# A change to a kernel

A Trainium2 kernel in raw Bass. Each change is traced through the code before it is run; then its result is given, and at the end why.

## The inputs

From the reference program:

~~~python
D_MODEL = 1024
BATCH = 1
SEQ = 256
DEPTH = 2
HEAD_DIM = 64
SWA_Q_HEADS = 8
SWA_KV_HEADS = 2
SWA_G = SWA_Q_HEADS // SWA_KV_HEADS
DSA_Q_HEADS = 8
DSA_KV_HEADS = 1
DSA_G = DSA_Q_HEADS // DSA_KV_HEADS
IDX_HEADS = 8
IDX_DIM = 32
TOPK_MAX = 256
WINDOW = 128
BLOCK = 128
ROPE_THETA = 10000.0
PLE_DIM = 256
MIX_WIDTH = (SWA_Q_HEADS + DSA_Q_HEADS) * HEAD_DIM
D_FF = -(-(8 * D_MODEL) // (3 * 256)) * 256
DN_ALPHA = (2 * DEPTH) ** 0.25
DN_BETA = (8 * DEPTH) ** -0.25
LN_EPS = 1e-5
NEG = -1e30
IN_SIZES = (SWA_Q_HEADS * HEAD_DIM, SWA_KV_HEADS * HEAD_DIM, SWA_KV_HEADS * HEAD_DIM,
            DSA_Q_HEADS * HEAD_DIM, DSA_KV_HEADS * HEAD_DIM, DSA_KV_HEADS * HEAD_DIM,
            IDX_HEADS * IDX_DIM, IDX_DIM, IDX_HEADS)
IN_COLS = sum(IN_SIZES)
MEM_LEN = 256
MLA_HEADS = 8
MLA_NOPE = 64
MLA_ROPE = 32
MLA_V = 64
MLA_Q_RANK = 384
MLA_KV_RANK = 256
ROPE_BASE = 10000.0
NSA_HEADS = 8
NSA_KV_HEADS = 2
NSA_GROUP = NSA_HEADS // NSA_KV_HEADS
NSA_DH = 64
def setup_inputs(seed=0):
    out = dict(first_inputs(seed))
    for name, value in second_inputs(seed + 1).items():
        if name != "x":
            out[name + "_2"] = value
    return out
def setup_inputs(seed=0):
    import zlib
    import numpy as np
    out = dict(_drawn_inputs(seed))
    spreads = {}
    factors = {'attn_sinks': 8.0,
     'idx_k_g': 7.342,
     'idx_k_b': 8.0,
     'ln_in_g_2': 2.711,
     'ln_mem_g_2': 8.0,
     'ln_mem_b_2': 5.586,
     'mla_cq_g_2': 8.0,
     'mla_ckv_g_2': 8.0,
     'nsa_pe_k_2': 8.0,
     'nsa_w1_k_2': 3.11,
     'nsa_b1_k_2': 8.0,
     'nsa_w2_k_2': 3.294,
     'nsa_pe_v_2': 8.0,
     'nsa_b1_v_2': 8.0,
     'ffn_conv_b_2': 6.466}
    for name, (base, spread) in spreads.items():
        noise = np.random.default_rng([zlib.crc32(name.encode()), seed]).standard_normal(out[name].shape)
        drawn = base * np.exp(spread * noise) if base else spread * noise
        out[name] = __import__('jax').numpy.asarray(drawn.astype(out[name].dtype))
    for name, factor in factors.items():
        out[name] = (out[name] * factor).astype(out[name].dtype)
    return out
~~~

## The kernel

This version passes the check below. Parts that the changes do not touch are left out, as marked.

~~~python
from contextlib import ExitStack
import math
import numpy as np
import concourse.bass as bass
from concourse import mybir
F32 = mybir.dt.float32
F32R = mybir.dt.float32r
I32 = mybir.dt.int32
ALU = mybir.AluOpType
ACT = mybir.ActivationFunctionType
AX = mybir.AxisListType
P = 128
S = 256
NT = S // P
D = 1024
KD = D // P
L = 2
TC = 256
FF = 2816
FS = FF // TC
H = 8
DH = 64
LN_EPS = 1e-5
RMS_EPS = 1e-6
ALPHA = (2 * L) ** 0.25
MASKED = -1e31
NEG = -1e30
TAKEN = -3e38
TOPK = min(256, S // 4)
LOWEST = -3.4e38
QA, KA, VA, QB, KB, VB, QI, KI, WI, IN1 = 0, 512, 640, 768, 1280, 1344, 1408, 1664, 1696, 1704
IN1_GROUPS = ((KB, IN1), (QB, KB), (QA, 512), (512, QB))
CQ, CKV, KR, NQ, KC, KSL, VSL, KWN, VWN, GL, IN2 = 0, 384, 640, 672, 1184, 1440, 1568, 1696, 1824, 1952, 1976
IN2_GROUPS = ((0, 512), (512, 1024), (1024, 1536), (1536, IN2))
QR, KVR = 384, 256
XR = 2 * NT
NC = 15
MD = 96
KVW = 160
SLOTS1 = (1, 2, 3, 5, 7, 9)
# ... lines 41 to 48 stand in the diff
LAG_STEP = 6
NL = 5
NW = 3
SWA, DSA, SLC, WIN, MLA = "swa", "dsa", "slc", "win", "mla"
def constants():
    i = np.arange(P)[:, None]
    j = np.arange(S)[None, :]
    diag = (j - P) > i
    causal = np.where(diag, MASKED, 0.0)
    band = np.where(diag | ((j < P) & (j <= i)), MASKED, 0.0)
    slope = 2.0 ** -np.arange(1, H + 1)
    dist = P + i - j
    alibi = np.where(dist[:, None, :] < 0, MASKED, -slope[None, :, None] * dist[:, None, :] * DH ** 0.5)
    t = np.arange(NT)[None, :, None, None] * P + i[:, :, None, None]
    end = np.arange(NC + 1)[None, None, None, :] * 16 + 31
    ok = (end <= t) & (end < NC * 16 + 31)
    cmp = np.where(ok, -slope[None, None, :, None] * (t - end), NEG)
    valid = (np.arange(NT)[None, :] * P + i >= 31).astype(np.float64)
    inv = (10000.0 ** -(np.arange(32) / 32)).astype(np.float32)
    ang = (np.arange(S, dtype=np.float32)[:, None] * inv[None, ::2]).astype(np.float32)
    ang = ang.reshape(NT, P, 16).transpose(1, 0, 2).reshape(P, NT * 16)
    out = {
        "ident": np.eye(P), "causal": causal, "band": band, "alibi": alibi.reshape(P, H * S),
        "cmpbias": cmp.reshape(P, NT * H * (NC + 1)), "valid": valid,
        "inv": np.broadcast_to(inv, (P, 32)), "mcos": np.cos(ang), "msin": np.sin(ang),
    }
    return {k: np.ascontiguousarray(v, dtype=np.float32) for k, v in out.items()}
def down_steps(s):
    if s == FS:
        return [FS - 2, FS - 1]
    return [s - 1] if 1 <= s < LAG_STEP else [s - 2] if s > LAG_STEP else []
def plan_tiles(w):
    tiles = []
    geo = {}
    def rows(a):
        return a.rearrange("(k p) n -> p k n", p=P)
    def by_groups(block, name, l, a, groups):
        q = 0
        for g, (c0, c1) in enumerate(groups):
            pieces = 2 if c1 - c0 > TC else 1
            kt = KD // pieces
            for piece in range(pieces):
                key = (block, name, l, q)
                tiles.append((key, a[:, piece * kt:(piece + 1) * kt, c0:c1]))
                geo[key] = (g, piece * kt, piece == pieces - 1)
                q += 1
    halves = ((0, 512), (512, 1024))
    def ffn(block, l, gate, up, down):
        def gu(s):
            tiles.append(((block, "g", l, s), gate[:, :, s * TC:(s + 1) * TC]))
            tiles.append(((block, "u", l, s), up[:, :, s * TC:(s + 1) * TC]))
        def d(s):
            tiles.append(((block, "d", l, s), down[:, 2 * s:2 * s + 2, :]))
        for s in range(FS + 1):
            if s < FS:
                gu(s)
            for j in down_steps(s):
                d(j)
    def memory_tile(n):
        lm, k = n // 16, n // 2 % 8
        tiles.append(((2, "kv", lm, k), rows(w["xa_wkv_2"][lm])[:, :, k * TC:(k + 1) * TC]))
    def memory_tiles(block, l):
        for n in range(FIRST_HALF[block, l], FIRST_HALF[block, l] + len(SLOTS1), 2):
            memory_tile(n)
    for l in range(L):
        tiles.append(((1, "pp", l, 0), rows(w["w_pp"][l])))
        by_groups(1, "in", l, rows(w["w_in"][l]), IN1_GROUPS)
        memory_tiles(1, l)
# ... lines 117 to 121 left out
    for l in range(L):
# ... lines 123 to 131 left out
        for k in range(4):
            tiles.append(((2, "xq", l, k), rows(w["xa_wq_2"][l])[:, :, k * TC:(k + 1) * TC]))
        by_groups(2, "xo", l, rows(w["xa_wo_2"][l]), halves)
        if FFN_HALF[l] is not None:
# ... lines 136 to 149 left out
def plan_between(ti):
    behind = {(2, "in", 0, 2): BORDER_HALF}
    for l in range(L):
        behind[(2, "xq", l, 1)] = XQ_HALF[l]
        if FFN_HALF[l] is not None:
# ... lines 155 to 157 left out
    both = [(q, t) for q in range(head, n - tail) for t in range(NT)]
    return ([(q, t) for t in range(NT) for q in range(head)] + both +
            [(q, t) for t in range(NT) for q in range(n - tail, n)])
def plan_units():
# ... lines 162 to 166 left out
    chunk0, m = [], 0
    for _, _, _, t in units:
        for _ in range(2):
            chunk0.append(m)
            m += t + 1
    chunk0.append(m)
    return units, chunk0
# ... lines 174 to 177 left out
def build(nc, w, c, out):
# ... lines 179 to 209 left out
    slots = {1: SLOTS1, 2: SLOTS2}
    units, chunk0 = plan_units()
    def memory_slot(block, l, step):
        if step not in slots[block]:
            return None
        return FIRST_HALF[block, l] + slots[block].index(step)
# ... lines 216 to 220 left out
    with ExitStack() as ctx:
# ... lines 222 to 242 left out
        pt = sb("pt", [4, 512])
# ... lines 244 to 294 left out
        psa = ctx.enter_context(nc.psum_tensor("psa", [P, 4, 512], F32))
# ... lines 296 to 347 left out
        pt_done = sem("pt_done")
        pt_ready = sem("pt_ready")
        pv_done = sem("pv_done")
# ... lines 351 to 384 left out
        cmp_turned = sem("cmp_turned")
        cmp_pT = sem("cmp_pT")
# ... lines 387 to 416 left out
        ptok = pt[:, 0, :].rearrange("p (t d) -> p t d", t=NT)
        pT = [cblocks[:, 2048:2560].rearrange("p (k s) -> p k s", k=2), r3[:, 0:512].rearrange("p (k s) -> p k s", k=2)]
        between_stage = pt[:, 3, :].rearrange("p (b c) -> p b c", b=2)
        stage = [r1[:, 3584:4096].rearrange("p (b c) -> p b c", b=2), gb[:, 1, 512:1024].rearrange("p (b c) -> p b c", b=2)]
# ... lines 421 to 438 left out
        cx = pt[:, 1:3, :].rearrange("p a b -> p (a b)").rearrange("p (q s) -> p q s", q=4)
# ... lines 440 to 454 left out
        def place(buf, i):
# ... lines 456 to 458 left out
        def tile_flat(buf, i):
            ap = tiles[i][1]
            return place(buf, i)[:, 0:ap.shape[1] * ap.shape[2]]
# ... lines 462 to 478 left out
        def add_norm(key, g, b, place=gb):
            norms[key] = dict(n=len(norms) - (block_two in norms), g=g, b=b, place=place,
# ... lines 481 to 483 left out
        norms[(2, "mem", 0)] = dict(n=1, place=None)
# ... lines 485 to 518 left out
        kv_halves = nc.dram_tensor("kv_halves", (L * 8 * 2, P, TC), F32, kind="Internal").ap()
# ... lines 520 to 555 left out
        block = ctx.enter_context(nc.Block())
        @block.sync
        def _(sp):
# ... lines 559 to 562 left out
            def load_gb(key):
                x = norms[key]
                if x["place"] is gb2:
                    sp.wait_ge(x_ready, XR * (norms[(1, "1", 1)]["n"] + 1))
                elif x["n"]:
                    sp.wait_ge(x_ready, XR * max(z["n"] + 1 for z in norms.values() if z["place"] is gb and z["n"] < x["n"]))
                sp.dma_start(x["place"][:, 0, :], x["g"].partition_broadcast(P)).then_inc(gb_loaded, 16)
                sp.dma_start(x["place"][:, 1, :], x["b"].partition_broadcast(P)).then_inc(gb_loaded, 16)
            small = [(dst, src, params_loaded) for dst, src in param_dmas]
            small += [(dst, src, consts_loaded) for dst, src in const_dmas]
            for i in load_order:
                key = tiles[i][0]
                if i in gb_before and gb_before[i][0:2] == (2, "1"):
                    lx = gb_before[i][2]
                    sp.wait_ge(pv_done, 2 * (unit0(2, lx) + 6))
# ... lines 578 to 611 left out
                if i >= 3:
                    some = 10 if i < 5 else len(small)
                    for dst, src, arrived in small[0:some]:
                        sp.dma_start(dst, src).then_inc(arrived, 16)
# ... lines 616 to 620 left out
        def _(pe):
# ... lines 622 to 624 left out
            def product(o, lh, ll, rh, rl, first, last):
                pe.matmul(o, lh, rh, start=first, stop=False)
# ... lines 627 to 666 left out
            def by_features(key, bank, ah, al, ready=None):
                wh, wl = take(key)
                kt = wh.shape[1]
                for ch in range(TC // P):
                    for k in range(kt):
                        if ready is not None and ch == 0:
# ... lines 673 to 677 left out
            def by_features_wide(key, bank0, free, ready=None):
                wh, wl = take(key)
                for ch in range(TC // P):
# ... lines 681 to 683 left out
                    for k in range(KD):
                        if ready is not None and ch == 0:
# ... lines 686 to 693 left out
            def by_features_by_token(keys, ready, read, turns):
                views = [bank.rearrange("p (i s) -> p i s", i=2) for bank in (psw[:, b, :] for b in range(4))]
                for i, key in enumerate(keys):
                    pe.wait_ge(hi_ready, rank[ti[key]] + 1)
                    wh = tile_view("hi", ti[key])
                    if i:
                        read()
                    for ch in range(TC // P):
                        for k in range(KD):
                            turns_ready(ready, 0, k)
                            pe.matmul(views[2 * i + ch][:, :, 0:P], wh[:, k, ch * P:(ch + 1) * P],
                                      xboth[:, :, k, 0:P], start=k == 0, stop=False)
                turns()
                for i, key in enumerate(keys):
                    wh, wl = take(key)
                    for ch in range(TC // P):
                        cols = slice(ch * P, (ch + 1) * P)
                        for k in range(KD):
                            turns_ready(ready, 1, k)
                            pe.matmul(views[2 * i + ch][:, :, P:S], wh[:, k, cols], xboth[:, :, k, P:S],
                                      start=False, stop=False)
                            ins = pe.matmul(views[2 * i + ch][:, 0, :], wl[:, k, cols], xhi[:, k, :],
                                            start=False, stop=k == KD - 1)
                    ins.then_inc(tile_done, 1)
            def norm_turns(key, t, src=xtok, staged=None):
                for b in range(2):
                    if staged is not None:
                        pe.wait_ge(kv_staged, staged + b + 1)
                    pe.wait_ge(x_ready, XR * norms[key]["n"] + 2 * t + b + 1)
                    for kk in range(4):
                        k = 4 * b + kk
                        ins = pe.transpose(turned_bank(t, b)[:, kk, :], src[:, t, k * P:(k + 1) * P], ident[:])
                    ins.then_inc(mem_turned if key[1] == "mem" else act_turned, 1)
            def p_turns(l, bank):
                pe.wait_ge(p_loaded, 16 * (l + 1))
                for kk in range(2):
                    for t in range(NT):
                        ins = pe.transpose(psw[:, bank, kk * S + t * P:kk * S + (t + 1) * P],
                                           ptok[:, t, kk * P:(kk + 1) * P], ident[:])
                ins.then_inc(p_turned, 1)
            def memory_half(n, out=psa[:, 3, 0:TC]):
                key, half = (2, "kv", n // 16, n // 2 % 8), n % 2
                pe.wait_ge(*loaded(ti[key]))
                weight, piece = tile_view("raw", ti[key]), slice(half * P, (half + 1) * P)
                for k in range(KD):
                    if key[3] < 4:
                        ins = pe.matmul(out, weight[:, k, piece], memT[:, k, :], start=k == 0, stop=k == KD - 1)
                    else:
                        ins = pe.matmul(out, memT[:, k, piece], weight[:, k, :], start=k == 0, stop=k == KD - 1)
                ins.then_inc(tile_done if half else kv_part, 1)
            def half_in_step(n):
                if n:
                    pe.wait_ge(kv_staged, n)
                memory_half(n)
            def memory_between(n, banks):
                for half in range(2):
                    memory_half(n + half, banks[:, 2 + half, 0:TC])
            def attention(block, l, qT, kT, v, first_values=lambda t: None, filler=lambda step: None):
                first = 2 * unit0(block, l)
                count = 2 * sum(1 for x in units if x[0] == block and x[1] == l)
                for i in range(first, first + count + 3):
                    if i < first + count:
                        u, hf = divmod(i, 2)
                        kind, t = units[u][2:]
                        nk = (t + 1) * P
                        if i >= 2:
                            pe.wait_ge(smax_done, i - 1)
                        for b in range(2):
                            for a in range(2):
                                h = a * 4 + hf * 2 + b
# ... lines 764 to 776 stand in the diff
                        if hf == 0 and kind != WIN:
                            if mix_part(kind, t):
                                pe.wait_ge(mix_ready, mix0(block, l) + mix_part(kind, t))
                            if kind == SLC:
                                first_values(t)
                        pe.wait_ge(pt_ready, chunk0[n + 1])
                        for a in range(2):
                            for kb in range(t + 1):
                                for b in range(2):
                                    q = (b * 2 + a) * (t + 1) + kb
                                    h = a * 4 + hf * 2 + b
                                    m = chunk0[n] + q // 4
                                    ins = pe.matmul(psa[64 * b:64 * b + DH, 2, (h // 2) * P:(h // 2 + 1) * P],
                                                    v(kind, h, kb), pt[:, m % 4, (q % 4) * P:(q % 4 + 1) * P],
                                                    start=kb == 0 and kind not in (SLC, WIN),
# ... lines 792 to 797 stand in the diff
                        kind, t = units[u][2:]
                        pe.wait_ge(prob_ready, n + 1)
                        blk = [(b, a, kb) for b in range(2) for a in range(2) for kb in range(t + 1)]
                        for q, (b, a, kb) in enumerate(blk):
                            h = a * 4 + hf * 2 + b
                            m = chunk0[n] + q // 4
                            if q % 4 == 0 and m >= 2:
                                pe.wait_ge(pt_ready, m - 1)
                            ins = pe.transpose(psa[:, m % 2, (q % 4) * P:(q % 4 + 1) * P],
# ... lines 807 to 814 stand in the diff
                    pe.wait_ge(hid_ready, g + 1)
                    wh, wl = take((block, "d", l, j))
                    col = slice(half * 512, (half + 1) * 512)
                    hh, hl = hidden(j)
                    for kk in range(2):
                        tok = slice(kk * S + t * P, kk * S + (t + 1) * P)
                        ins = product(psa[:, 2 * t + half, :], hh[:, tok], hl[:, tok],
                                      wh[:, kk, col], wl[:, kk, col], j == 0 and kk == 0, j == FS - 1 and kk == 1)
                    return ins
                for s in range(FS):
                    f = f0 + s
                    def gate_free(bank):
                        if s:
                            pe.wait_ge(ffn_summed, 2 * f - 1)
                        else:
                            first_free(bank)
                    def up_free(bank):
                        if s:
                            pe.wait_ge(ffn_summed, 2 * f)
                        else:
                            first_free(bank)
                    if s == 0 and turns is not None:
                        by_features_by_token([(block, "g", l, s), (block, "u", l, s)], norm_key,
                                             lambda: pe.wait_ge(xo_joined, l + 1), turns)
                    else:
                        by_features_wide((block, "g", l, s), 0, gate_free, norm_key if s == 0 else None)
                        by_features_wide((block, "u", l, s), 2, up_free)
                    if s == FS - 1:
                        behind_up()
                    for j in down_steps(s):
                        for t in range(NT):
                            for half in range(2):
                                ins = down(j, t, half)
                        ins.then_inc(tile_done, 1)
                for t in range(NT):
                    for half in range(2):
                        ins = down(FS - 2, t, half)
                    if t == 1:
                        ins.then_inc(tile_done, 1)
                    for half in range(2):
                        ins = down(FS - 1, t, half)
                        ins.then_inc(tile_done if t == 1 and half == 1 else part_done, 1)
            pe.wait_ge(ones_ready, 1)
            pe.wait_ge(gb_loaded, 32)
            for j in range(2):
                for half in range(2):
                    ins = pe.matmul((psa if j == 0 else psw)[:, 2 + half, :], ones[0:1, :],
                                    gb_row[:, j, half * 512:(half + 1) * 512], start=True, stop=True)
                    ins.then_inc(gb_spread, 1)
            pe.wait_ge(ident_loaded, 16)
            p_turns(0, 0)
            norm_turns((1, "in", 0), 0)
            for l in range(L):
                x_in = (1, "in", 0) if l == 0 else (1, "2", l - 1)
                pe.wait_ge(p_ready, l + 1)
                pe.wait_ge(*loaded(ti[(1, "pp", l, 0)]))
                weight = tile_view("raw", ti[(1, "pp", l, 0)])
                for t in range(NT):
                    if t and l:
                        norm_turns(x_in, 0)
                    for half in range(2):
                        for kk in range(2):
                            tok = slice(t * P, (t + 1) * P)
                            col = slice(half * 512, (half + 1) * 512)
                            ins = pe.matmul(psw[:, 2 * t + half, :], pT[l][:, kk, tok], weight[:, kk, col],
                                            start=kk == 0, stop=kk == 1)
                        ins.then_inc(tile_done if t and half else pp_part, 1)
                def head_turns(q):
# ... lines 883 to 959 left out
            for l in range(L):
                x_in = (2, "in", 0) if l == 0 else (2, "3", l - 1)
                if l == 0:
                    memory_half(BORDER_HALF, psw[:, 2, 0:TC])
                norm_turns(x_in, 0)
                def second_turns():
                    if l == 0:
                        memory_half(BORDER_HALF + 1, psw[:, 3, 0:TC])
# ... lines 968 to 989 left out
                for q in range(5):
# ... lines 991 to 996 left out
                    for kk in range(2):
                        for t in range(NT):
                            if q < 2:
                                src = nqp[:, t, (2 * q + kk) * P:(2 * q + kk + 1) * P]
                            elif q == 2:
                                c0 = (KSL, KWN)[kk]
                                src = proj2[:, t, c0:c0 + P]
                            else:
                                src = kdup[:, t, 2 * (q - 3) + kk, :, :].rearrange("p e d -> p (e d)")
                            ins = pe.transpose(psa[:, q % 4, kk * S + t * P:kk * S + (t + 1) * P], src, ident[:])
# ... lines 1007 to 1049 left out
                def compressed(step):
                    if step == 3:
                        pe.wait_ge(cmp_shifted, l + 1)
                    if step == CMP_STEPS[2] + 1:
                        pe.wait_ge(cmp_pT, l + 1)
                    if step == CMP_STEPS[0]:
# ... lines 1056 to 1065 left out
                    if step == CMP_STEPS[1]:
# ... lines 1067 to 1074 left out
                    if step == CMP_STEPS[2]:
                        pe.wait_ge(kv_staged, FIRST_HALF[2, l] + sum(x < CMP_STEPS[2] for x in SLOTS2))
# ... lines 1077 to 1102 left out
                pe.wait_ge(kv_staged, FIRST_HALF[2, l] + len(SLOTS2))
# ... lines 1104 to 1124 left out
                def cross_values(h):
                    pe.wait_ge(xpT_ready, 4 * l + h + 1)
                    for ch in range(2):
                        for m in range(2):
                            f = 2 * h + ch
                            ins = pe.matmul(psa[:, h, ch * S:(ch + 1) * S], xvt[:, m, f * P:(f + 1) * P],
                                            pt[:, h, m * S:(m + 1) * S], start=(m == 0), stop=(m == 1))
# ... lines 1132 to 1139 left out
                cross_values(0)
                cross_turns(2)
                cross_values(1)
                cross_turns(3)
                cross_values(2)
                cross_values(3)
                token_stage(2, "xo", l, 4, (2, "xa", l), 0, 3, lambda g, t: None,
                            {(3, 1): lambda: norm_turns((2, "2", l), 0)})
                if FFN_HALF[l] is not None:
                    memory_between(FFN_HALF[l], psa)
                ffn(2, l, FS * (L + l), (2, "2", l),
                    turns=lambda: norm_turns((2, "2", l), 1, staged=FFN_HALF[l]))
        @block.scalar
        def _(act):
            nxt = [0]
            def split(i):
                act.wait_ge(*loaded(i))
                if i not in extra and hi_room(i):
                    act.wait_ge(tile_done, hi_room(i))
                nc.scalar.activation(tile_flat("hi", i), tile_flat("raw", i), ACT.Copy).then_inc(hi_ready, 1)
            def serve(key):
                while nxt[0] < len(split_order) and hi_room(split_order[nxt[0]]) <= ti[key] + 1:
                    split(split_order[nxt[0]])
                    nxt[0] += 1
            def serve_extra(key):
                while nxt[0] <= rank[ti[key]]:
                    split(split_order[nxt[0]])
                    nxt[0] += 1
            def turned_hi(key, t, hi=xhi):
                for b in range(2):
                    act.wait_ge(act_turned, 4 * turn[key] + 2 * t + b + 1)
                    nc.scalar.activation(hi[:, 4 * b:4 * b + 4, t * P:(t + 1) * P], turned_bank(t, b),
                                         ACT.Copy).then_inc(act_hi, 1)
            def mixed_hi(key):
                for b in range(4):
                    act.wait_ge(act_turned, 4 * turn[key] + b + 1)
                    nc.scalar.activation(xhi[:, 2 * b:2 * b + 2, :], bank2(psa, b), ACT.Copy).then_inc(act_hi, 1)
            def evict(block, name, l, n, head, copy, before={}, behind={}):
                for q, t in passes(n, head, 0):
                    key = (block, name, l, q)
                    g, _, whole = geo[key]
                    if (q, t) in before:
                        before[(q, t)]()
                    if whole:
                        if t == 0:
                            act.wait_ge(part_done, part[(block, name, l, g)])
                        else:
                            act.wait_ge(tile_done, ti[key] + 1)
                        copy(g, t)
                    if t == 1:
                        serve(key)
                    if (q, t) in behind:
                        behind[(q, t)]()
            def around_norm(block, name, l, norm_key, by_features, extra_key, halves=None):
                serve_extra(extra_key)
                serve((block, name, l, 0))
                serve((block, name, l, 1))
                turned_hi(norm_key, 0)
                serve((block, name, l, 2))
                serve((block, name, l, 3))
                if halves is not None:
                    for half in range(2):
                        memory_store(halves + half, between_stage[:, half, :], psa[:, 2 + half, 0:TC])
                if by_features:
                    turned_hi(norm_key, 1)
            def ffn_low(block, l, s, i):
                act.wait_ge(tile_done, ti[(block, "gu"[i], l, s)] + 1)
                nc.scalar.activation(low_part[:, i], psw[:, 2 * i:2 * i + 2, S:2 * S], ACT.Copy).then_inc(low_out, 1)
# ... lines 1208 to 1214 stand in the diff
                    act.wait_ge(kv_part, n // 2 + 1)
# ... lines 1216 to 1221 stand in the diff
                first = 2 * unit0(block, l)
                count = 2 * sum(1 for x in units if x[0] == block and x[1] == l)
                for i in range(first, first + count + 3):
                    if i - 3 >= first and i % 2 == 0:
                        kind, t = units[(i - 3) // 2][2:]
                        if kind != SLC:
                            j = mix_part(kind, t)
                            act.wait_ge(pv_done, i - 2)
# ... lines 1230 to 1235 stand in the diff
                        nk = (t + 1) * P
                        act.wait_ge(smax_done, i + 1)
                        if kind == SWA:
                            hs = esink[:, u % 2, 1, :].rearrange("p (a q) -> p a q", a=2)[:, :, 2 * hf:2 * hf + 2]
                            nc.scalar.activation(hs, esink[:, u % 2, 0, :].rearrange(
                                "p (a q) -> p a q", a=2)[:, :, 2 * hf:2 * hf + 2], ACT.Exp)
                        for b in range(2):
                            for a in range(2):
                                h = a * 4 + hf * 2 + b
                                ins = nc.scalar.activation(soft[:, u % 2, h, 0:nk], soft[:, u % 2, h, 0:nk], ACT.Exp,
# ... lines 1246 to 1263 stand in the diff
                act.dma_start(dst, src).then_inc(angles_loaded, 16)
            for j in range(2):
                for half in range(2):
                    act.wait_ge(gb_spread, 2 * j + half + 1)
                    nc.scalar.activation(gb[:, j, half * 512:(half + 1) * 512], (psa if j == 0 else psw)[:, 2 + half, :],
                                         ACT.Copy).then_inc(gb_ready, 1)
            p_out(0, 0)
            turned_hi((1, "in", 0), 0)
            split(1)
            act.wait_ge(angles_ready, 1)
            nc.scalar.activation(angs[:, 4:6, :], angs[:, 4:6, :], ACT.Sin).then_inc(sines_ready, 1)
            for l in range(L):
                x_in = (1, "in", 0) if l == 0 else (1, "2", l - 1)
                for t in range(NT):
                    for half in range(2):
                        if t and half:
                            act.wait_ge(tile_done, ti[(1, "pp", l, 0)] + 1)
                        else:
                            act.wait_ge(pp_part, 3 * l + 2 * t + half + 1)
                        nc.scalar.activation(ple[:, t, half * 512:(half + 1) * 512], psw[:, 2 * t + half, :],
                                             ACT.Copy).then_inc(pp_ready, 1)
                    if t == 0 and l == 0:
                        split(2)
                        nxt[0] = 2
                    elif t == 0:
                        turned_hi(x_in, 0)
                serve((1, "pp", l, 0))
                def second_tokens():
                    turned_hi(x_in, 1)
                def heads_out(q):
                    act.wait_ge(heads_turned, 8 * l + q + 1)
                    grp = head_groups[q]
                    nb = len(grp)
                    nc.scalar.activation(headT[:, grp[0]:grp[0] + nb, :],
                                         bank2(psa if q < 2 else psw, q % 4)[:, 0:nb, :], ACT.Copy).then_inc(heads_ready, 1)
                def rectified(t):
                    nk = (t + 1) * P
                    act.wait_ge(iscores_done, NT * l + t + 1)
                    if t == 1:
                        act.wait_ge(icomb_done, NT * l + 1)
                    for j in range(4):
                        ins = nc.scalar.activation(relu[:, j:8:4, 0:nk], bank2(psa, j)[:, :, 0:nk], ACT.Relu)
                    ins.then_inc(relu_done, 1)
                def params_out():
                    if l == 0:
                        act.wait_ge(params_turned, 1)
                        for j, n in enumerate(param_rows):
                            ins = nc.scalar.activation(pcol[:, j, 0:n], psa[:, 2 + j // 4, (j % 4) * P:(j % 4) * P + n],
                                                       ACT.Copy)
                        ins.then_inc(params_ready, 1)
                def memory_out():
                    if l == 0:
                        act.wait_ge(params_ready, 1)
                        act.wait_ge(mem_turned, 2 * NT)
                        for k in range(KD):
                            nc.scalar.activation(memT[:, k, :].rearrange("p (t s) -> p t s", t=NT),
                                                 psa[:, k // 4:4:2, (k % 4) * P:(k % 4) * P + P], ACT.Identity,
                                                 bias=pcol[:, 0, mem_row + KD + k:mem_row + KD + k + 1],
                                                 scale=pcol[:, 0, mem_row + k:mem_row + k + 1]).then_inc(mem_ready, 1)
                def first_heads_out():
                    heads_out(0)
                    heads_out(1)
                def proj_out(g, t):
                    c0, c1 = IN1_GROUPS[g]
                    nc.scalar.activation(proj1[:, t, c0:c1], token_bank(g, t)[:, 0:c1 - c0],
                                         ACT.Copy).then_inc(proj_ready, 1)
                evict(1, "in", l, 7, 3, proj_out, {(1, 0): second_tokens},
                      {(2, 1): params_out, (3, 1): memory_out, (4, 1): first_heads_out, (5, 1): lambda: rectified(0)})
# ... lines 1332 to 1357 left out
            for l in range(L):
                x_in = (2, "in", 0) if l == 0 else (2, "3", l - 1)
                if l == 0:
                    memory_store(BORDER_HALF, between_stage[:, 0, :], psw[:, 2, 0:TC])
                    turned_hi(x_in, 0)
                def second_tokens():
                    if l == 0:
                        memory_store(BORDER_HALF + 1, between_stage[:, 1, :], psw[:, 3, 0:TC])
                    turned_hi(x_in, 1)
                def latent_out():
                    for b in range(3):
                        act.wait_ge(c_turned, 3 * l + b + 1)
                        for kk in range(2 if b < 2 else 1):
                            k = 2 * b + kk
                            row = cqg_row(l) + k if k < 3 else ckvg_row(l) + k - 3
                            ins = nc.scalar.activation(ctmp[:, k, :], psa[:, b, kk * S:(kk + 1) * S], ACT.Copy,
                                                       scale=pcol[:, 0, row:row + 1])
                        ins.then_inc(c_v, 1)
                def proj2_out(g, t):
                    c0, c1 = IN2_GROUPS[g]
                    nc.scalar.activation(proj2[:, t, c0:c1], token_bank(g, t)[:, 0:c1 - c0],
                                         ACT.Copy).then_inc(proj2_ready, 1)
# ... lines 1380 to 1382 left out
                for j in range(2):
                    act.wait_ge(tile_done, ti[(2, "uq", l, j)] + 1)
                    nc.scalar.activation(qm[:, :, j * 384:(j + 1) * 384], psw[:, 2 * j:2 * j + 2, 0:384],
                                         ACT.Copy).then_inc(qm_ready, 1)
                    serve((2, "uq", l, j))
                for q in range(5):
                    act.wait_ge(nsa_turned, 5 * l + q + 1)
                    if q < 3:
                        nc.scalar.activation(nsaT[:, 2 * q:2 * q + 2, :], bank2(psa, q), ACT.Copy).then_inc(nsa_ready, 1)
                    else:
                        i = 2 * (q - 3)
                        nc.scalar.activation(cx[0:64, i:i + 2, :], bank2(psa, q % 4)[0:64], ACT.Copy)
                        nc.scalar.activation(cx[64:128, i:i + 2, 0:S - 1], bank2(psa, q % 4)[64:128, :, 1:S],
                                             ACT.Copy).then_inc(nsa_ready, 1)
                act.wait_ge(tile_done, ti[(2, "ukv", l, 0)] + 1)
                for t in range(NT):
                    kv = psw[:, 2 * t:2 * t + 2, :].rearrange("p b (h c) -> p (b h) c", h=4)
                    nc.scalar.activation(kvm[:, t, :, 0:DH], kv[:, :, DH:P], ACT.Copy)
                    ins = nc.scalar.activation(kvm[:, t, :, DH:P], kv[:, :, 0:DH], ACT.Copy)
                ins.then_inc(kvm_ready, 1)
                serve((2, "ukv", l, 0))
                for b in range(4):
                    act.wait_ge(mla_turned, 8 * l + b + 1)
                    nc.scalar.activation(mqT[0:MD, 2 * b:2 * b + 2, :], bank2(psa, b)[0:MD], ACT.Copy).then_inc(mla_ready, 1)
                for i in range(2):
                    act.wait_ge(tile_done, ti[(2, "w1", l, i)] + 1)
                    nc.scalar.activation(hrow[0:2 * NC, i, :], psw[0:2 * NC, 2 + i, 0:P], ACT.Copy).then_inc(cmp_out, 1)
                for b in range(4):
                    act.wait_ge(mla_turned, 8 * l + b + 5)
                    nc.scalar.activation(mkT[0:MD, 2 * b:2 * b + 2, :], bank2(psa, b)[0:MD], ACT.Copy).then_inc(mla_ready, 1)
# ... lines 1413 to 1418 left out
                def compressed(step):
                    if step == CMP_STEPS[1] + 1:
# ... lines 1421 to 1423 left out
                    if step == CMP_STEPS[2]:
                        act.wait_ge(cmp_turned, l + 1)
                        nc.scalar.activation(pcT, psa[:, 3, :].rearrange("p (j q) -> p j q", j=4),
                                             ACT.Copy).then_inc(cmp_pT, 1)
# ... lines 1428 to 1437 left out
                def cross_turned(h):
# ... lines 1439 to 1442 left out
                    nc.scalar.activation(pt[:, h, :], psa[:, h, :], ACT.Copy).then_inc(xpT_ready, 1)
                for h in range(4):
                    act.wait_ge(tile_done, ti[(2, "xq", l, h)] + 1)
                    nc.scalar.activation(xqT[:, 2 * h:2 * h + 2, :], bank2(psw, h), ACT.Copy).then_inc(xq_ready, 1)
# ... lines 1447 to 1456 left out
                for s in range(FS + 1):
                    f = FS * (L + l) + s
                    if s < FS:
# ... lines 1460 to 1479 left out
                        nc.scalar.activation(hidden(s)[0], hidf, ACT.Copy).then_inc(hid_hi, 1)
# ... lines 1481 to 1491 left out
        def _(dve):
# ... lines 1493 to 1507 left out
            def norm(key, x, t, signal=True):
# ... lines 1509 to 1517 left out
                v.scalar_tensor_tensor(out=x[:, t, :], in0=x[:, t, :], scalar=meanvar[:, t, 0:1],
                                       in1=nm["place"][:, 0, :], op0=ALU.subtract, op1=ALU.mult)
# ... lines 1520 to 1522 left out
                for half in range(2):
                    h = slice(half * 512, (half + 1) * 512)
                    ins = v.scalar_tensor_tensor(out=x[:, t, h], in0=x[:, t, h], scalar=rstd[:, t:t + 1],
                                                 in1=nm["place"][:, 1, h], op0=ALU.mult, op1=ALU.add)
# ... lines 1527 to 1554 left out
            def attention(block, l, mask, scale, between=lambda step: None):
                first = 2 * unit0(block, l)
                count = 2 * sum(1 for x in units if x[0] == block and x[1] == l)
                for i in range(first, first + count + 3):
                    if i < first + count:
# ... lines 1560 to 1563 left out
                        if u >= 2:
                            dve.wait_ge(pt_done, chunk0[i - 3])
# ... lines 1566 to 1581 left out
                    if first <= i - 1 < first + count:
# ... lines 1583 to 1597 left out
                    if i < first + count:
                        between(i - first)
                    if i - 3 >= first and i % 2 == 0:
# ... lines 1601 to 1607 left out
                    if i - first in LO_STEPS[block]:
                        serve(memory_key(block, l, LO_STEPS[block].index(i - first)))
# ... lines 1610 to 1644 left out
            def ffn_norm(block, l, norm_key, join, next_key=None, turn_key=None, early=True):
# ... lines 1646 to 1655 left out
                def norms_of(t):
                    norm(norm_key, xtok, t, next_key is None)
                    if next_key is not None:
# ... lines 1659 to 1669 left out
                if turn_key is not None:
# ... lines 1671 to 1679 left out
            def angles():
# ... lines 1681 to 1697 left out
                for j in range(2):
                    src = angs[:, 0, :]
                    for cc in (c1, c2, c3):
                        v.scalar_tensor_tensor(out=angs[:, 4 + j, :], in0=angs[:, 1 + j, :], scalar=-cc, in1=src,
                                               op0=ALU.mult, op1=ALU.add)
                        src = angs[:, 4 + j, :]
# ... lines 1704 to 1894 left out
            for l in range(L):
                for k in range(8):
                    serve((2, "in", l, k))
                    if k == 3:
                        dve.wait_ge(proj2_ready, 8 * l + 4)
                        for j, (c0, n) in enumerate(((CQ, QR), (CKV, KVR))):
                            for t in range(NT):
                                src = proj2[:, t, c0:c0 + n]
                                v.tensor_tensor_reduce(out=mtmp[:, :, :].rearrange("p i c -> p (i c)")[:, 0:n], in0=src,
                                                       in1=src, scale=1.0 / n, scalar=RMS_EPS, op0=ALU.mult,
# ... lines 1905 to 1908 left out
                        for j, (c0, n) in enumerate(((CQ, QR), (CKV, KVR))):
                            for t in range(NT):
                                src = proj2[:, t, c0:c0 + n]
                                ins = v.tensor_scalar(src, src, rstdc[:, 2 * j + t:2 * j + t + 1], None, ALU.mult)
# ... lines 1913 to 1952 left out
                for i in range(2):
                    dve.wait_ge(nsa_ready, 5 * l + 4 + i)
                    dve.drain()
                    for gr in range(2):
                        for jh in range(2):
                            src = cx[:, 2 * i + gr, :].rearrange("p (n r) -> p r n", r=16)[:, 0:16:2, jh:jh + NC]
                            row = pe_row(l, i) + 8 * jh
                            ins = v.tensor_tensor(cf[i][:, 8 * jh:8 * jh + 8, gr, :], src,
# ... lines 1961 to 1973 left out
                def compressed(step):
                    if step == CMP_STEPS[0]:
# ... lines 1976 to 1981 left out
                    if step == CMP_STEPS[1]:
# ... lines 1983 to 1993 left out
                    if step == CMP_STEPS[2] - 1:
# ... lines 1995 to 2071 left out
        def _(pool):
# ... lines 2073 to 2080 left out
            def attention(block, l):
                first = 2 * unit0(block, l)
                count = 2 * sum(1 for x in units if x[0] == block and x[1] == l)
                for i in range(first, first + count):
# ... lines 2085 to 2095 left out
            for l in range(L):
                pool.wait_ge(ki_var, l + 1)
                g.tensor_tensor(rstd[:, 0:NT], vare[:, 0:NT], mhalf[:, 0:NT], ALU.pow).then_inc(ki_rstd, 1)
                t1 = pt[:, 1:3, :].rearrange("p a b -> p (a b)")[:, 0:640].rearrange("p (h d) -> p h d", h=10)
                t2 = pt[:, 2:4, :].rearrange("p a b -> p (a b)")[:, 384:1024].rearrange("p (h d) -> p h d", h=10)
# ... lines 2101 to 2160 left out
~~~

## The check

Each version is built for the chip and then run in the instruction-level simulator with its race detector on. The run must end, and the outputs must be finite and agree with the reference within bounds. A version can fail by a data race, a semaphore race, a deadlock, NaN or inf, wrong values, a read of memory that it has not written, or a refusal by the build. The simulator fills memory that was never written with NaN and refuses most reads of bytes that still belong to an earlier tile.

## Change 1, to the kernel above

~~~diff
--- before.py
+++ after.py
@@ -41,8 +41,8 @@
 SLOTS2 = (1, 3, 5, 9, 11, 13)
 FIRST_HALF = {(1, 0): 0, (1, 1): 6, (2, 0): 14, (2, 1): 24}
 BORDER_HALF = 12
-HI_STEPS = {1: (7, 8, 9), 2: (10, 11, 13)}
-LO_STEPS = {1: (8, 9, 10), 2: (12, 13, 14)}
+HI_STEPS = {1: (6, 8, 9), 2: (10, 12, 13)}
+LO_STEPS = {1: (7, 9, 10), 2: (11, 13, 14)}
 XQ_HALF = (20, 30)
 FFN_HALF = (22, None)
 CMP_STEPS = (0, 1, 4)
@@ -764,13 +764,10 @@
                                 ins = pe.matmul(psw[:, 2 * (i % 2) + a, b * S:b * S + nk],
                                                 qT(kind, h, t), kT(kind, h, nk), start=True, stop=True)
                         ins.then_inc(scores_done, 1)
-                    half_ahead = block == 2 and i - first == SLOTS2[0]
-                    if not half_ahead:
-                        filler(i - first)
                     half_now = memory_slot(block, l, i - first)
-                    if half_ahead:
+                    if half_now is not None and i % 2:
                         half_in_step(half_now)
-                        filler(i - first)
+                    filler(i - first)
                     for n in (i - 4, i - 3) if i % 2 == 0 and i - 4 >= first else ():
                         u, hf = divmod(n, 2)
                         kind, t = units[u][2:]
@@ -792,6 +789,8 @@
                                                     stop=kb == t and (kind not in (SLC, WIN) or
                                                                       (kind == WIN and hf == a == 1)))
                         ins.then_inc(pv_done, 1)
+                    if half_now is not None and i % 2 == 0:
+                        half_in_step(half_now)
                     if first <= i - 2 < first + count:
                         n = i - 2
                         u, hf = divmod(n, 2)
@@ -807,8 +806,6 @@
                                                soft[:, u % 2, h, kb * P:(kb + 1) * P], ident[:])
                             if q % 4 == 3:
                                 ins.then_inc(pt_done, 1)
-                    if not half_ahead and half_now is not None:
-                        half_in_step(half_now)
             def ffn(block, l, f0, norm_key, behind_up=lambda: None, first_free=lambda bank: None, turns=None):
                 def down(j, t, half):
                     g = f0 + j
@@ -1208,7 +1205,7 @@
             def p_out(l, bank):
                 act.wait_ge(p_turned, l + 1)
                 nc.scalar.activation(pT[l], bank2(psw, bank), ACT.Copy).then_inc(p_ready, 1)
-            def memory_store(n, place, src=psa[:, 3, 0:TC]):
+            def memory_store(n, place, src=psa[:, 3, 0:TC], send=True):
                 if n % 2:
                     act.wait_ge(tile_done, ti[(2, "kv", n // 16, n // 2 % 8)] + 1)
                 else:
@@ -1216,6 +1213,9 @@
                 if n >= 2:
                     act.wait_ge(kv_stored[n % 2], 16 * (n // 2))
                 nc.scalar.activation(place, src, ACT.Copy).then_inc(kv_staged, 1)
+                if send:
+                    memory_send(n, place)
+            def memory_send(n, place):
                 act.wait_ge(kv_staged, n + 1)
                 act.dma_start(kv_halves[n], place).then_inc(kv_stored[n % 2], 16)
             def attention(block, l, filler=lambda step: None):
@@ -1230,6 +1230,18 @@
                             nc.scalar.activation(xhi[:, 2 * j - 2 * t:2 * j - 2 * t + 4, t * P:(t + 1) * P],
                                                  psa[:, 2, :].rearrange("p (k s) -> p k s", k=4),
                                                  ACT.Copy).then_inc(mix_hi, 1)
+                    filler(i - first)
+                    if first <= i - 2 < first + count:
+                        n = i - 2
+                        for m in range(chunk0[n], chunk0[n + 1]):
+                            act.wait_ge(pt_done, m + 1)
+                            if m >= 4:
+                                owner = max(x for x in range(len(chunk0) - 1) if chunk0[x] <= m - 4)
+                                act.wait_ge(pv_done, owner + 1)
+                            nc.scalar.activation(pt[:, m % 4, :], psa[:, m % 2, :], ACT.Copy).then_inc(pt_ready, 1)
+                    half = memory_slot(block, l, i - first)
+                    if half is not None:
+                        memory_store(half, stage[block - 1][:, half % 2, :], send=False)
                     if i < first + count:
                         u, hf = divmod(i, 2)
                         kind, t = units[u][2:]
@@ -1246,18 +1258,8 @@
                                                            bias=nmx[:, u % 2, h:h + 1], scale=1.0,
                                                            accum_out=den[:, u % 2, h:h + 1])
                         ins.then_inc(exp_done, 1)
-                    filler(i - first)
-                    if first <= i - 2 < first + count:
-                        n = i - 2
-                        for m in range(chunk0[n], chunk0[n + 1]):
-                            act.wait_ge(pt_done, m + 1)
-                            if m >= 4:
-                                owner = max(x for x in range(len(chunk0) - 1) if chunk0[x] <= m - 4)
-                                act.wait_ge(pv_done, owner + 1)
-                            nc.scalar.activation(pt[:, m % 4, :], psa[:, m % 2, :], ACT.Copy).then_inc(pt_ready, 1)
-                    half = memory_slot(block, l, i - first)
                     if half is not None:
-                        memory_store(half, stage[block - 1][:, half % 2, :])
+                        memory_send(half, stage[block - 1][:, half % 2, :])
                     if i - first in HI_STEPS[block]:
                         serve(memory_key(block, l, HI_STEPS[block].index(i - first)))
             for dst, src in angle_dmas:
~~~

### Trace

**Step 1, the diff in order.**
- `HI_STEPS` and `LO_STEPS` move the ACT and DVE steps that call `serve(memory_key(...))`.
- PE `attention`, first hunk: an odd-step half now runs ahead of `filler` at every odd step. Before, this happened only at `SLOTS2[0]` of block 2. It touches `psa[:, 3, 0:TC]`, `kv_staged`, `kv_part` and `tile_done`.
- PE, second and third hunks: an even-step half moves from after the transposes to between the values and the transposes.
- ACT `memory_store` gains `send`, and `memory_send` holds the DMA to `kv_halves` and `kv_stored`.
- ACT `attention`: `filler`, the copies into `pt[:, m % 4, :]` and the store without its send now precede the Exp. The send follows it.

**Step 2, can the ACT reordering hang?**
With local numbers, ACT step i now waits for `pt_done` of n = i-2 before Exp(i). PE step i transposes n after `prob_ready` n+1 = i-1. The printed bounds put DVE's work on i-1 in step i, so probabilities i-2 belong to DVE step i-1. They need Exp(i-2), which ACT issued two steps earlier.

At i = 2, Exp(0) precedes transposes(0). At i = 5, transposes(3) need Exp(3) from ACT step 3. At the last trips, i = count+1 and count+2, there is no Exp left. No cycle appears.

**Step 3, slot reuse in `pt`.**
A copy m >= 4 waits `pv_done` of the owner of m-4. With two chunks per n, the owner is n-2 = i-4. For even i, PE does values i-4 and i-3 in step i before transposes(i-2). For odd i, value i-4 was done in step i-1. With one chunk per n the owner is n-2 or older. The line `act.wait_ge(pv_done, owner + 1)` can be met and still guards the slot.

**Step 4, the store and the split send.**
The store waits for the half's `kv_part` or `tile_done`. On PE that half needs scores(i), and on even steps also the values, whose `pt_ready` target `chunk0[i-2]` is filled by ACT step i-1. It needs nothing from Exp(i). `half_in_step(n)` waits `kv_staged` n, raised by an earlier store.

The send still begins with `act.wait_ge(kv_staged, n + 1)`, and `stage` reuse is guarded by `kv_stored[n % 2]` before the next write of that half. Calls outside attention keep `send=True`. This part holds.

**Step 5, bank 3 of `psa` in block 2.**
Does any other work use the bank that the half writes? ACT's `compressed(4)`, with `CMP_STEPS[2]` = 4, waits `cmp_turned` and then copies:
`nc.scalar.activation(pcT, psa[:, 3, :]..., ACT.Copy).then_inc(cmp_pT, 1)`.
It reads all 512 columns of bank 3. The half at step 5 (`SLOTS2[2]` = 5) is a matmul into `psa[:, 3, 0:TC]`, columns 0 to 255 of that bank.

PE's guard is in its own `compressed`:
`if step == CMP_STEPS[2] + 1: pe.wait_ge(cmp_pT, l + 1)`, that is, at step 5.

Before the change, `half_ahead` was true only at step 1. At step 5 `filler(5)` therefore took the `cmp_pT` wait, and the half came at the end of the step. After the change 5 is odd and `half_now` is not None, so PE runs `half_in_step` and only then `filler(5)` with its wait. The guard now stands behind the write it protected.

**Step 6, does some other wait order the copy before that half?**
PE's queue between the turn at step 4 and the half at step 5 is taken for l = 0, in local numbers.
- Values 0 and 1 at step 4 wait `pt_ready` `chunk0[1]` and `chunk0[2]`, both filled by ACT step 3 at the latest.
- Transposes(2) wait `prob_ready` 3, which needs Exp(2) from ACT step 2. They also wait `pt_ready` m-1, which covers chunks up to m-2. With two chunks, the last m is `chunk0[3]-1`, so the target is `chunk0[2]`, again ACT step 3.
- Scores(5) wait `smax_done` 4, which is smax of step 3. The printed lines show no dependence of it on ACT step 4.
- `half_in_step(16)` waits `kv_staged` 16. The sixteenth store is half 15 at ACT step 3, before ACT reaches `filler(4)`.
- `memory_half` waits only for its tile to be loaded.

None of these follows ACT's `filler(4)`. ACT may also begin step 4 with a wait of `pv_done` i-2 = 2 and a mix copy before reaching the `pcT` copy, when unit 0 is not SLC. PE raises that `pv_done` in the middle of step 4 and goes straight on. The copy can therefore still be running, or not have started, when the half's first matmul is issued.

For l = 1, `FIRST_HALF[2, 1]` = 24, the half is 26, and `kv_staged` 26 is again met by the store at step 3.

**Step 7, is the touch a real conflict?**
The half writes columns 0 to 255 with `start=k == 0`, the same bytes ACT reads. The Trainium skill's PSUM page says the engines run unsynchronised here: TensorE writing and ScalarE reading one bank and quadrant at once raises an error, and the reads mostly return wrong data. The bytes overlap and the accesses are unordered, so the values can be wrong even without simultaneity.

**Step 8, step 3 of block 2.**
PE's `if step == 3: pe.wait_ge(cmp_shifted, l + 1)` is likewise overtaken by the half at step 3. Whether DVE reads bank 3 before `cmp_shifted` lies in left-out lines, so no finding rests on it. The wait has no printed step-3 body of its own, which makes a second instance plausible.

**Step 9, remaining places.**
- At step 1 of block 2 the half preceded `filler` before as well, so that order is unchanged.
- In block 1, step 2 is the only even slot. Its half follows the value slot, which is empty at i = 2, and writes bank 3, while values use bank 2 and transposes banks 0 and 1. Block 1's filler is left out.
- The moved `serve` steps rest on `hi_room`, which is left out.

**Step 10, weighing.**
The ACT reordering has no visible cycle and `pt` stays guarded. The overtaken `cmp_pT` wait leaves ACT's read of `psa[:, 3, :]` and PE's write of `psa[:, 3, 0:TC]` unordered in both layers. The race detector should report this whatever the values turn out to be. A similar race at step 3 may be met earlier and would be of the same kind. The forecast is a data race in PSUM bank 3.

Verdict before the run: it fails with a data race (chance of passing: 6 in 100).

### Result

The version failed with a data race.

~~~text
PsumBankConflict: PSUM bank conflict (core 0): Activation READ(psa) and the earlier PE WRITE(psa) both use PSUM bank 7, partitions 0-31, and nothing orders them: the earlier instruction is PE instruction #3729 and engine Activation is only synchronized with PE instructions through #3715.
Prior Instruction I-5036 :  PE Matmult out=[dt.float32@psa_set+1536:[[2048, 128], [1, 256]]] in=[dt.float32@memT_set+256:[[2048, 128], [1, 256]], dt.float32@raw_set+256:[[10240, 128], [1, 128]]] start_tensor_calc=False stop_tensor_calc=False tile_size=(128, 128) tile_position=(0, 0) 
Current Instruction I-10532 : ACT Activation wait:S[cmp_turned]>=1 out=[dt.float32@cblocks_set:[[2560, 128], [1, 512]]] in=[dt.float32@psa_set+1536:[[2048, 128], [1, 512]], 0, 1, 0] func=ActivationFunctionType.Copy  update:S[cmp_pT]++1
~~~

## Trying a fix

Step 5 found this fault. `psa_set+1536` is bank 3 of `psa`; I-5036 is half 16's k = 1 matmul at step 5; I-10532 is the `pcT` copy, `cmp_turned` 1 meaning l = 0. The likely twin at step 3, `cmp_shifted`, is mended too.

~~~diff
--- before.py
+++ after.py
@@ -766,7 +766,11 @@
                         ins.then_inc(scores_done, 1)
                     half_now = memory_slot(block, l, i - first)
+                    half_ahead = block == 1 or i - first == SLOTS2[0]
+                    if not half_ahead:
+                        filler(i - first)
                     if half_now is not None and i % 2:
                         half_in_step(half_now)
-                    filler(i - first)
+                    if half_ahead:
+                        filler(i - first)
                     for n in (i - 4, i - 3) if i % 2 == 0 and i - 4 >= first else ():
                         u, hf = divmod(n, 2)
~~~

At steps 3 and 5 of block 2, PE takes the waits of `cmp_shifted` and `cmp_pT` before the half, as the passing kernel did. ACT's `filler(4)` needs only PE's earlier turn, so no new cycle shows. Block 1 and step 1 keep the order that ran before the message. The left-out waits behind the moved `serve` steps, and layer 1 of block 2, could still hide a second fault; a pass is likely. Chance of passing: 84 in 100.

The patched version passed the check.

The pass confirms the cause: with `filler(5)` and its `cmp_pT` wait ahead of the half, the fault is cured, though the patched version was not run on a chip. The patch adds more order than the reported fault needs. The step 3 twin was a guess at left-out lines: the failing run reached step 5 without a report there. At steps 9, 11 and 13 the calls are swapped too, but `filler` emits nothing there. The half-first order at steps 3 and 5 is given up in block 2.

## Why change 1 failed

The deciding rule is in the Trainium skill's PSUM page: a TensorE write and a ScalarE read of one bank and quadrant must be ordered. Before the change `half_ahead` held only at step 1, so at step 5 `filler` took the wait before the half. A run on the chip could go wrong too: colliding reads return wrong data, and even an earlier write destroys columns 0 to 255.

The trace in hindsight. Steps 5 and 6 decided it and hold: the wait was overtaken at step 5, and no other printed wait stood behind ACT's copy. Step 8's "makes a second instance plausible", repeated in step 10 as "may be met earlier", was a guess on left-out lines. The failing run had issued layer 0's step 3 half before `filler(3)` and reported nothing there. The pass of the patched version settles, for the simulator, the ACT reordering and split send of steps 2 to 4 and the unseen `hi_room` doubt of step 9. The failing run stopped in layer 0, so layer 1's instance of the race was not shown.

To carry over. When an instruction is moved ahead of a callback on the same queue, check each step's waits inside that callback; one of them may be the only order between that instruction and another engine's conflicting access to the same bytes or the same PSUM bank and quadrant.
